# A change to a kernel

A Trainium2 kernel in raw Bass. Each change is traced through the code before it is run; then its result is given, and at the end why.

## The inputs

From the reference program:

~~~python
D_MODEL = 1024
BATCH = 1
SEQ = 512
DEPTH = 1
N_MIXERS = 2
RMS_EPS = 1e-6
MLA_HEADS = 8
QK_NOPE_DIM = 128
QK_ROPE_DIM = 64
V_HEAD_DIM = 128
Q_LORA_RANK = 384
KV_LORA_RANK = 256
ROPE_THETA = 10000.0
Q_BLOCK = 128
MLA_WIDTH = MLA_HEADS * V_HEAD_DIM
MLA_QK_DIM = QK_NOPE_DIM + QK_ROPE_DIM
MLA_IN_WIDTH = Q_LORA_RANK + KV_LORA_RANK + QK_ROPE_DIM + MLA_WIDTH
HYENA_WIDTH = D_MODEL
HYENA_ORDER = 2
SHORT_CONV = 3
POS_EMB_DIM = 33
POS_BANDS = (POS_EMB_DIM - 1) // 2
FILTER_HIDDEN = 64
N_DIRS = 2
DECAY_TARGET = 1e-2
FAST_DECAY_PCT = 0.3
SLOW_DECAY_PCT = 1.5
MIN_DECAY = math.log(DECAY_TARGET) / SLOW_DECAY_PCT
MAX_DECAY = math.log(DECAY_TARGET) / FAST_DECAY_PCT
FILTER_OUT_GAIN = 0.05
HYENA_IN_WIDTH = (HYENA_ORDER + 1) * HYENA_WIDTH + HYENA_WIDTH
GLA_HEADS = 4
GLA_DK = D_MODEL // 2
GLA_DV = D_MODEL
GLA_GATE_RANK = 16
GLA_TAU = 16.0
GLA_CHUNK = 64
DSA_HEADS = 8
DSA_HEAD_DIM = 128
DSA_LATENT = 256
IDX_HEADS = 8
IDX_DIM = 64
DSA_TOPK = 256
def setup_inputs(seed=0):
    out = dict(first_inputs(seed))
    for name, value in second_inputs(seed + 1).items():
        if name != "x":
            out[name + "_2"] = value
    return out
def setup_inputs(seed=0):
    import zlib
    import numpy as np
    out = dict(_drawn_inputs(seed))
    spreads = {}
    factors = {'l0_norm': 8.0,
     'l0_q_norm': 8.0,
     'l0_kv_norm': 8.0,
     'final_norm': 10.643,
     'gla_w_gate_up_2': 3.104,
     'gla_b_gate_2': 8.0,
     'gla_norm_g_2': 19.182,
     'dsa_kv_norm_g_2': 4.52,
     'norm2_g_2': 8.96}
    for name, (base, spread) in spreads.items():
        noise = np.random.default_rng([zlib.crc32(name.encode()), seed]).standard_normal(out[name].shape)
        drawn = base * np.exp(spread * noise) if base else spread * noise
        out[name] = __import__('jax').numpy.asarray(drawn.astype(out[name].dtype))
    for name, factor in factors.items():
        out[name] = (out[name] * factor).astype(out[name].dtype)
    return out
~~~

## The kernel

This version passes the check below. Parts that the changes do not touch are left out, as marked.

~~~python
from contextlib import ExitStack
import numpy as np
import concourse.bass as bass
from concourse import mybir
F32 = mybir.dt.float32
F32R = mybir.dt.float32r
U32 = mybir.dt.uint32
ALU = mybir.AluOpType
ACT = mybir.ActivationFunctionType
AXX = mybir.AxisListType.X
P = 128
T = 512
# ... lines 13 to 29 left out
GLA_STEPS = [("project", 0), ("project", 1), ("mix", 0), ("project", 2), ("mix", 1), ("project", 3), ("mix", 2),
             ("mix", 3)]
VEC = {}
# ... lines 33 to 42 left out
PLAN = ([("l0_in", i, ITEM) for i in range(7)]
        + [(name, i, n) for i in range(4) for name, n in (("l0_uq", 1152), ("l0_ukv", 1024))]
        + [("l0_out", i, ITEM) for i in range(4)] + [("w_small", None, 1024)]
        + [item for n, (what, h) in enumerate(GLA_STEPS)
           for item in [("w_gla", 3 * h + j, ITEM) for j in (range(2) if what == "project" else (2,))]
# ... lines 48 to 53 left out
IT = {}
for _i, (_name, _k, _) in enumerate(PLAN):
    IT[_name, _k] = _i
# ... lines 57 to 63 left out
    def of(self, step):
        self.n += self.by
        if self.counting:
            assert step not in self.at, step
            self.at[step] = self.n
        assert self.at[step] == self.n, step
        return self.sem
# ... lines 71 to 77 left out
    def wait_ge(self, *steps):
        for sem, value in steps:
            if self.passed.get(sem.name, 0) < value:
                self.passed[sem.name] = value
                self.engine.wait_ge(sem, value)
class Counted:
    def then_inc(self, sem, by=1):
        return self
    def matmul(self, *args, **kwargs):
        return self
    def wait_ge(self, *args):
        return self
# ... lines 90 to 94 left out
        self.free, self.of = free, {}
    def fill(self, q, step):
        b, emptied = self.free.pop(0)
        self.of[step] = b
        for sig, name in emptied:
            q.wait_ge(sig[name])
        return b
    def give(self, step, *emptied):
        self.free.append((self.of[step], emptied))
# ... lines 104 to 125 left out
def build(nc, ins, out):
    ctx = ExitStack()
    with ctx:
# ... lines 129 to 145 left out
        yhl = low.enter_context(nc.sbuf_tensor("yhl", [P, 8192], F32R))
# ... lines 147 to 151 left out
        l0_banks, mla_banks, out_banks, gla_banks, sel_banks = (Banks(free) for _ in range(5))
        dsa_banks, mix_banks, pq_banks, u_banks, v_banks = (Banks(free) for _ in range(5))
# ... lines 154 to 158 left out
        def V(name, j):
            o, _ = VEC[name]
# ... lines 161 to 169 left out
        X, Y = Parts(xhl, 4096), Parts(yhl, 4096)
# ... lines 171 to 189 left out
        pe_sel, act_sel, dve_sel, pool_sel = (sig(n) for n in ("pe_sel", "act_sel", "dve_sel", "pool_sel"))
# ... lines 191 to 197 left out
        spent = {}
# ... lines 199 to 204 left out
        def before(i, half):
            if TURN[i] < 2:
                return ()
            s, step = spent[SPLIT[TURN[i] - 2], half]
            return (s[step],)
        def by_half(i):
            name, k, _ = PLAN[i]
            return name not in ("l0_uq", "l0_ukv", "w_small") and not (name == "w_gla" and k % 3 == 1)
        def load_raw(e, q, i):
            name, k, _ = PLAN[i]
# ... lines 215 to 220 left out
        def split_hi(e, q, i, halves=(0, 1)):
            (hi, _), src, n = hi_lo(i), raw_at(i), PLAN[i][2] // 2
            for half in halves:
                q.wait_ge(in_first["half"] if i + half == 0 else in_raw[i % NR][i], *before(i, half))
                s = slice(half * n, half * n + n)
                e.activation(hi[:, s], src[:, s], ACT.Copy).then_inc(act_hi.of((i, half)))
        def split_lo(e, q, i, halves=(0, 1)):
            (hi, lo), src, n = hi_lo(i), raw_at(i), PLAN[i][2] // 2
            for half in halves:
                s = slice(half * n, half * n + n)
                q.wait_ge(in_first["half"] if i + half == 0 else in_raw[i % NR][i], act_hi[i, half], *before(i, half))
                e.tensor_tensor(lo[:, s], src[:, s], F(hi[:, s]), ALU.subtract).then_inc(dve_lo.of((i, half)))
        def mm3(e, q, o, a, b, ready, nk, ks=None):
            for k in ks or range(nk):
                q.wait_ge(*ready(k))
# ... lines 236 to 243 left out
        def project(e, q, b, i, c, src, ready, nk=8, width=256):
            half = c if by_half(i) else 1
            q.wait_ge(act_hi[i, half], dve_lo[i, half])
            return mm3(e, q, b, chunk(i, c, width), src, ready, nk)
        def square_sums(e, q, b, g, src, first):
            q.wait_ge(in_cst["cst"])
            for qt in range(NT):
                m = mul(e, b[:, 4 * g + qt:4 * g + qt + 1], src[:, qt * P:(qt + 1) * P], ones[:, 0:1],
# ... lines 252 to 263 left out
        def copy(e, dst, src):
            return e.activation(dst, src, ACT.Copy)
# ... lines 266 to 269 left out
        ada_w = [loc(1024) for _ in range(3)]
# ... lines 271 to 309 left out
        def tensor_l0(e, q):
            for ch in range(14):
                i = IT["l0_in", ch // 2]
                b = l0_banks.fill(q, ("in", ch))
                project(e, q, b, i, ch % 2, X, x_ready).then_inc(pe_l0.of(("in", ch)))
                spent[i, ch % 2] = pe_l0, ("in", ch)
# ... lines 316 to 345 left out
        def scalar_l0(e, q):
            e.dma_start(vec[:, :], ins["vecs"]).then_inc(in_vec.of("vec"), 16)
            split_hi(e, q, 0, (0,))
            for k in range(8):
                q.wait_ge(dve_l0["x gain", k])
                copy(e, X(k)[0], l0_xn[k % 2]).then_inc(act_l0.of(("x", k)))
                if k == 1:
                    split_hi(e, q, 0, (1,))
# ... lines 354 to 358 left out
            split_hi(e, q, 1)
            q.wait_ge(in_c["l0"])
            e.activation(silc, silc, ACT.Silu).then_inc(act_l0.of("silc"))
            for ch in range(14):
                if ch > 1:
                    split_hi(e, q, ch // 2 + 1, (ch % 2,))
# ... lines 365 to 394 left out
            split_hi(e, q, 8)
        def vector_l0(e, q):
            e.memset(eps, EPS).then_inc(dve_l0.of("eps"))
            q.wait_ge(in_vec["vec"])
            for k in range(8):
# ... lines 400 to 403 left out
                if k == 0:
                    split_lo(e, q, 0, (0,))
                q.wait_ge(act_l0["x", k], dve_l0["x gain", k])
                hi, lo = X(k)
                e.tensor_tensor(lo, l0_xn[k % 2], F(hi), ALU.subtract).then_inc(dve_l0.of(("x", k)))
                if k == 3:
                    split_lo(e, q, 0, (1,))
            split_lo(e, q, 1)
            for ch in range(14):
                if ch > 1:
                    split_lo(e, q, ch // 2 + 1, (ch % 2,))
# ... lines 415 to 463 left out
            split_lo(e, q, 8)
            o, _ = VEC["b_ada_2"]
# ... lines 466 to 479 left out
        mla_p = [[loc(T) for _ in range(2)] for _ in range(NT)]
        mla_pt = loc(4 * T)
        mla_ptv = mla_pt.rearrange("p (c q) -> p c q", c=4)
        mla_st = [loc(4) for _ in range(8)]
# ... lines 484 to 495 left out
        def tensor_mla(e, q):
            def head(hd):
                j, pair = hd % 2, hd // 2
                iq, ikv = IT["l0_uq", pair], IT["l0_ukv", pair]
                if j == 0:
                    b = mla_banks.fill(q, ("qp", hd))
                    project(e, q, b, iq, 2, CQ, c_ready, 3, 384).then_inc(pe_mla.of(("qp", hd)))
                    mla_banks.give(("qp", hd), (act_mla, ("qp", hd)))
                b = mla_banks.fill(q, ("q", hd))
                project(e, q, b, iq, j, CQ, c_ready, 3, 384).then_inc(pe_mla.of(("q", hd)))
# ... lines 506 to 511 left out
                else:
                    spent[iq, 0] = spent[iq, 1] = pe_mla, ("q", hd)
                b = mla_banks.fill(q, ("k", hd))
                project(e, q, b, ikv, j, CK, kv_ready, 2, 512).then_inc(pe_mla.of(("k", hd)))
                mla_banks.give(("k", hd), (dve_mla, ("k", hd)))
                if j == 1:
                    spent[ikv, 0] = spent[ikv, 1] = pe_mla, ("k", hd)
# ... lines 519 to 578 left out
        def scalar_mla(e, q):
# ... lines 580 to 613 left out
            for hd in range(H + 1):
# ... lines 615 to 624 left out
                elif hd + 1 < H:
                    split_hi(e, q, 9 + hd)
                    split_hi(e, q, 10 + hd)
        def vector_mla(e, q):
# ... lines 629 to 693 left out
            for hd in range(H + 1):
# ... lines 695 to 704 left out
                elif hd + 1 < H:
                    split_lo(e, q, 9 + hd)
                    split_lo(e, q, 10 + hd)
# ... lines 708 to 713 left out
        def xm_ready(k):
# ... lines 715 to 721 left out
        def tensor_out(e, q):
            for m in range(8):
# ... lines 724 to 727 left out
                else:
                    b = out_banks.fill(q, ("out", m))
                    project(e, q, b, i, c, Y0, og_ready).then_inc(pe_out.of(("out", m)))
                out_banks.give(("out", m), (dve_out, ("x2", m)))
                spent[i, c] = pe_out, ("out", m)
# ... lines 733 to 742 left out
        def scalar_out(e, q):
# ... lines 744 to 748 left out
            for m in range(8):
                if m > 1:
                    split_hi(e, q, IT["l0_out", m // 2] + 1, (m % 2,))
# ... lines 752 to 764 left out
        def modulate_act(e, q, act, dve, shift, x_spent, last=None):
            for k in range(8):
                t = out_part[k % 4]
                q.wait_ge(dve["gain", k], x_spent)
                e.activation(X(k)[0], t, ACT.Identity, bias=AD(shift, k)).then_inc(act.of(("x", k)))
# ... lines 770 to 772 left out
        def modulate_dve(e, q, act, dve, shift, R, last=None):
            q.wait_ge(dve["mod"])
            for k in range(10):
# ... lines 776 to 782 left out
                if k >= 2:
                    hi, lo = X(k - 2)
# ... lines 785 to 787 left out
        def vector_out(e, q):
# ... lines 789 to 793 left out
            for m in range(8):
                if m > 1:
                    split_lo(e, q, IT["l0_out", m // 2] + 1, (m % 2,))
# ... lines 797 to 808 left out
            split_lo(e, q, 20)
# ... lines 810 to 826 left out
        gla_sets = [tuple(loc(T) for _ in range(5)) + (loc(1024),) for _ in range(2)]
        gla_at = [loc(T), loc(T)]
        loc2 = Local(L2)
        S = [loc2(256) for _ in range(7)]
        la_c = la.rearrange("p (c i) -> p c i", c=8)
        def y_ready(k):
# ... lines 833 to 855 left out
        def act_gla_first(e, q, h):
            for half in range(2):
                q.wait_ge(dve_gla["normed", h, half])
                copy(e, Y(2 * h + half)[0], gla_sets[h % 2][(4, 2)[half]]).then_inc(act_gla.of(("y", 2 * h + half)))
# ... lines 860 to 878 left out
        def dve_gla_second(e, q, h):
            for half in range(2):
                hi, lo = Y(2 * h + half)
                q.wait_ge(act_gla["y", 2 * h + half], dve_gla["normed", h, half])
                e.tensor_tensor(lo, gla_sets[h % 2][(4, 2)[half]], F(hi), ALU.subtract).then_inc(dve_gla.of(("y", 2 * h + half)))
        def tensor_gla(e, q):
            i = IT["w_small", None]
            b = gla_banks.fill(q, "small")
            project(e, q, b, i, 0, X, xm_ready, 8, 128).then_inc(pe_gla.of("small"))
            gla_banks.give("small", (act_gla, "ik"))
            spent[i, 0] = spent[i, 1] = pe_gla, "small"
# ... lines 890 to 895 left out
            def first(h):
                i = IT["w_gla", 3 * h]
                for c, name in ((0, "q"), (1, "k")):
                    b = gla_banks.fill(q, (name, h))
                    project(e, q, b, i, c, X, xm_ready).then_inc(pe_gla.of((name, h)))
# ... lines 901 to 903 left out
                spent[i, 0], spent[i, 1] = (pe_gla, ("q", h)), (pe_gla, ("k", h))
# ... lines 905 to 911 left out
                for half in range(2):
                    b = gla_banks.fill(q, ("v", h, half))
                    for qt in (2 * half, 2 * half + 1):
                        for k in range(8):
                            m = mul3(e, b[:, qt % 2 * 256:(qt % 2 + 1) * 256], X(k, qt * P, (qt + 1) * P),
                                     (hi[:, k * 256:(k + 1) * 256], lo[:, k * 256:(k + 1) * 256]), qt % 2 == 0 and k == 0)
                    m.then_inc(pe_gla.of(("v", h, half)))
                    gla_banks.give(("v", h, half), (act_gla, ("v", h, half)))
                spent[i, 0] = spent[i, 1] = pe_gla, ("v", h, 1)
            def mix(h):
                E1, E2, E3, kd, ke, vtok = gla_sets[h % 2]
                atv = gla_at[h % 2].rearrange("p (t q) -> p t q", t=4)
                i = IT["w_gla", 3 * h + 2]
                b = gla_banks.fill(q, ("ke", h))
                q.wait_ge(dve_gla["k end", h])
                for c in range(4):
                    m = e.transpose(b[:, c * P:(c + 1) * P], E3[:, c * P:(c + 1) * P], ident)
                m.then_inc(pe_gla.of(("ke", h)))
                gla_banks.give(("ke", h), (act_gla, ("ke", h)))
                b = gla_banks.fill(q, ("at", h))
                for c in range(4):
                    s = slice(c * P, (c + 1) * P)
                    m = mul(e, b[:, s], E2[:, s], kd[:, s], c == 0)
                m.then_inc(pe_gla.of(("at", h)))
                gla_banks.give(("at", h), (act_gla, ("at", h, 1)))
                if h == 3:
                    gla_sums(e, q, 2)
                b = gla_banks.fill(q, ("r", h, 0))
                project(e, q, b, i, 0, X, xm_ready).then_inc(pe_gla.of(("r", h, 0)))
                gla_banks.give(("r", h, 0), (act_gla, ("r", h, 0)))
                if h == 3:
                    gla_root(e, q, 2)
                q.wait_ge(act_gla["ke", h], act_gla["v", h, 1])
                for n in range(4):
                    gla_banks.fill(q, ("u", h, n))
                for c in range(7):
                    o = 256 * (c // 2 % 2)
                    rows = slice(64 * (c % 2), 64 * (c % 2) + 64)
                    mul(e, gla_banks.of["u", h, c % 2 + 2 * (c // 4)][:, o:o + 256], ke[rows, (c // 2) * P:(c // 2 + 1) * P],
                        vtok[rows, (c // 2) * 256:(c // 2 + 1) * 256], o == 0).then_inc(pe_gla.of(("u", h, c)))
                for n in range(4):
                    gla_banks.give(("u", h, n), (dve_gla, ("state", h, 6)))
                b = gla_banks.fill(q, ("r", h, 1))
                project(e, q, b, i, 1, X, xm_ready).then_inc(pe_gla.of(("r", h, 1)))
                gla_banks.give(("r", h, 1), (act_gla, ("r", h, 1)))
                spent[i, 0], spent[i, 1] = (pe_gla, ("r", h, 0)), (pe_gla, ("r", h, 1))
                for half in range(2):
                    b = gla_banks.fill(q, ("o", h, half))
                    q.wait_ge(pool_gla["at", h])
                    for c in range(4):
                        mul(e, b[:, c * P:(c + 1) * P], vtok[:, c * 256 + half * P:c * 256 + (half + 1) * P], atv[:, c, :],
                            c == 0)
                    for c in range(1, 8):
                        q.wait_ge(dve_gla["state", h, c - 1])
                        m = mul(e, b[:, c * 64:(c + 1) * 64], S[c - 1][:, half * P:(half + 1) * P],
                                kd[:, c * 64:(c + 1) * 64], False, c == 7)
                    m.then_inc(pe_gla.of(("o", h, half)))
                for half in range(2):
                    gla_banks.give(("o", h, half), (dve_gla, ("gated", h, half)))
            for what, h in GLA_STEPS:
                if what == "project":
                    first(h)
                else:
                    mix(h)
        def scalar_gla(e, q):
            split_hi(e, q, 20)
            q.wait_ge(pe_gla["small"])
            copy(e, glow[64:96, :], gla_banks.of["small"][64:96, :]).then_inc(act_gla.of("glow"))
            copy(e, ik[0:64, :], gla_banks.of["small"][0:64, :]).then_inc(act_gla.of("ik"))
            q.wait_ge(pe_gla["iw"])
            e.activation(iw.rearrange("p (t h) -> p t h", t=4),
                         gla_banks.of["iw"][:, 0:P].rearrange("p (t h) -> p t h", t=4)[:, :, 16:24], ACT.Copy,
                         scale=8.0 ** -0.5).then_inc(act_gla.of("iw"))
            q.wait_ge(in_c["gla"])
            e.activation(gla_silc, gla_silc, ACT.Silu).then_inc(act_gla.of("silc"))
            def first(h):
                E1, E2, E3, kd, ke, vtok = gla_sets[h % 2]
                split_hi(e, q, IT["w_gla", 3 * h] + 1)
# ... lines 990 to 995 stand in the diff
                e.activation(E1, E1, ACT.Exp, scale=-1.0).then_inc(act_gla.of(("exp", h)))
                q.wait_ge(act_gla["exp", h])
                e.activation(E1, E1, ACT.Ln, bias=1.0).then_inc(act_gla.of(("ln", h)))
                q.wait_ge(dve_gla["la", h])
                e.activation(E1, la, ACT.Exp, scale=1.0 / 16).then_inc(act_gla.of(("decay", h)))
# ... lines 1001 to 1007 stand in the diff
            def mix(h):
                E1, E2, E3, kd, ke, vtok = gla_sets[h % 2]
                atv = gla_at[h % 2].rearrange("p (t q) -> p t q", t=4)
                q.wait_ge(pe_gla["ke", h])
                copy(e, ke, gla_banks.of["ke", h]).then_inc(act_gla.of(("ke", h)))
                q.wait_ge(pe_gla["at", h], pool_gla["zeros"])
                if h >= 2:
                    q.wait_ge(pe_gla["o", h - 2, 1])
                bv = gla_banks.of["at", h].rearrange("p (t q) -> p t q", t=4)
                for n in range(2):
                    s = slice(64 * n, 64 * n + 64)
                    copy(e, atv[s, :, s], bv[s, :, s]).then_inc(act_gla.of(("at", h, n)))
                if h == 3:
                    act_gla_root(e, q, 2)
                split_hi(e, q, IT["w_gla", 3 * h + 2] + 3)
                if h == 3:
                    act_gla_first(e, q, 2)
                for n, dst in ((0, ke), (1, E3)):
                    q.wait_ge(pe_gla["r", h, n], pe_gla["u", h, 6])
                    e.activation(dst, gla_banks.of["r", h, n], ACT.Silu).then_inc(act_gla.of(("r", h, n)))
                for half in range(2):
                    q.wait_ge(pe_gla["o", h, 1])
                    e.activation(vtok[:, half * T:(half + 1) * T], gla_banks.of["o", h, half], ACT.Square
                                 ).then_inc(act_gla.of(("square", h, half)))
                ready_root(e, q)
            for what, h in GLA_STEPS:
                if what == "project":
                    first(h)
                else:
                    mix(h)
        def vector_gla(e, q):
            q.wait_ge(in_rel["rel"])
            def first(h):
                E1, E2, E3, kd, ke, vtok = gla_sets[h % 2]
                split_lo(e, q, IT["w_gla", 3 * h] + 1)
                dve_gla_ada(e, q, IT["w_gla", 3 * h] + 2)
                if h >= 2:
                    dve_gla_recip(e, q, h - 2)
                dve_gla_ada(e, q, IT["w_gla", 3 * h] + 3)
                if h >= 2:
# ... lines 1048 to 1053 stand in the diff
                e.scalar_tensor_tensor(E2, E2, 0.0, E1, ALU.min, ALU.subtract).then_inc(dve_gla.of(("log", h)))
                q.wait_ge(dve_gla["log", h])
                if h > 0:
                    q.wait_ge(act_gla["grow", h - 1])
                e.tensor_tensor_scan(la, reset, E2, 0.0, ALU.mult, ALU.add).then_inc(dve_gla.of(("la", h)))
                q.wait_ge(dve_gla["la", h])
                e.tensor_tensor(E3.rearrange("p (c i) -> p c i", c=8), la_c[:, :, 63:64].broadcast_to([P, 8, 64]), la_c,
                                ALU.subtract).then_inc(dve_gla.of(("to end", h)))
                q.wait_ge(act_gla["decay", h], pe_gla["q", h])
                e.scalar_tensor_tensor(kd, gla_banks.of["q", h], 128.0 ** -0.5, E1, ALU.mult, ALU.mult
                                       ).then_inc(dve_gla.of(("kd", h)))
                q.wait_ge(act_gla["grow", h], pe_gla["k", h])
# ... lines 1066 to 1077 stand in the diff
                q.wait_ge(pe_gla["u", h, 6])
                if h > 0:
                    q.wait_ge(pe_gla["o", h - 1, 1])
                e.tensor_copy(S[0], gla_banks.of["u", h, 0][:, 0:256]).then_inc(dve_gla.of(("state", h, 0)))
                for c in range(1, 7):
                    o = 256 * (c // 2 % 2)
                    q.wait_ge(dve_gla["state", h, c - 1])
                    e.scalar_tensor_tensor(S[c], S[c - 1], E1[:, c * 64 + 63:c * 64 + 64],
                                           gla_banks.of["u", h, c % 2 + 2 * (c // 4)][:, o:o + 256], ALU.mult, ALU.add
                                           ).then_inc(dve_gla.of(("state", h, c)))
                if h == 3:
                    dve_gla_second(e, q, 2)
                dve_gla_ada(e, q, IT["w_gla", 3 * h + 2] + 2)
                for half in range(2):
                    g = (ke, E3)[half]
                    q.wait_ge(act_gla["square", h, half], act_gla["r", h, half])
                    e.tensor_tensor(g, gla_banks.of["o", h, half], g, ALU.mult).then_inc(dve_gla.of(("gated", h, half)))
            for what, h in GLA_STEPS:
                if what == "project":
                    first(h)
                else:
                    mix(h)
        def pool_gla_masks(e, q):
            q.wait_ge(pe_mla.all())
            for n, at in enumerate(gla_at):
                e.memset(at, 0.0).then_inc(pool_gla.of("zeros" if n else "zero"))
            for h in range(4):
                atv = gla_at[h % 2].rearrange("p (t q) -> p t q", t=4)
                q.wait_ge(act_gla["at", h, 1], pool_gla["zeros"])
                e.affine_select(out=atv, in_=atv, compare_op=ALU.is_ge, fill=0.0, base=0, pattern=[[0, 4], [1, 128]],
                                channel_multiplier=-1).then_inc(pool_gla.of(("at", h)))
        loc = Local(L, keep)
        ck, _ = loc(1024), loc(1536)
        iq = loc(4 * T)
        rl = [loc(T) for _ in range(3)]
        sel_tmp = loc(1024)
        sgs = [sel_tmp[:, 0:T], sel_tmp[:, T:2 * T]]
        m8 = loc(8)
        loc = Local(L, keep + 1024)
        Mb = loc(1280)
        mask = [Mb[:, 0:P], Mb[:, P:3 * P], Mb[:, 3 * P:6 * P], Mb[:, 6 * P:10 * P]]
        keep2 = loc.at
        uks = [ik, reset]
        def load_uk(e, q, hd):
            if hd >= 2:
                q.wait_ge(pe_dsa["v", hd - 2])
            e.dma_start(uks[hd % 2], ins["w_ukuv"][hd]).then_inc(in_uk[hd % 2].of(hd), 16)
        def sync_sel(e, q):
            load_ahead(e, q, 52, 57)
            q.wait_ge(pe_sel["index", 1, 7], dve_gla["la", 3])
            load_uk(e, q, 0)
            load_uk(e, q, 1)
            load_ahead(e, q, 58, 62)
        def tensor_sel(e, q):
            for c in range(4):
                i = IT["w_iq", c // 2]
                b = sel_banks.fill(q, ("iq", c))
                project(e, q, b, i, c % 2, X, xm_ready).then_inc(pe_sel.of(("iq", c)))
                if c < 2:
                    (gla_root if c else gla_sums)(e, q, 3)
                sel_banks.give(("iq", c), (act_sel, ("iq", c)))
                spent[i, c % 2] = pe_sel, ("iq", c)
            i = IT["w_dkv", 0]
            for c in range(2):
                b = sel_banks.fill(q, ("ck", c))
# ... lines 1143 to 1148 stand in the diff
                for hh in range(8):
                    rows = slice(64 * (hh % 2), 64 * (hh % 2) + 64)
                    at = hh // 2 * T + qt * P
                    b = sel_banks.fill(q, ("index", qt, hh))
                    mul(e, b[:, 0:n], iq[rows, at:at + P], ik[rows, 0:n], True, True).then_inc(pe_sel.of(("index", qt, hh)))
                    sel_banks.give(("index", qt, hh), (act_sel, ("index", qt, hh)))
                if qt == 3:
                    b = sel_banks.fill(q, "norm")
                    for c in range(2):
                        q.wait_ge(act_sel["square", c])
                        m = square_sums(e, q, b, 0, sel_tmp[:, c * T:(c + 1) * T], c == 0)
                    m.then_inc(pe_sel.of("sum"))
                elif qt == 2:
# ... lines 1162 to 1175 stand in the diff
                    split_hi(e, q, IT["w_iq", c // 2] + 1)
                if c == 0:
                    act_gla_root(e, q, 3)
                if c == 2:
                    act_gla_first(e, q, 3)
                q.wait_ge(pe_sel["iq", c], dve_gla["y", 5])
                copy(e, iq[:, c * T:(c + 1) * T], sel_banks.of["iq", c]).then_inc(act_sel.of(("iq", c)))
            split_hi(e, q, IT["w_dkv", 0] + 1)
            for c in range(2):
                q.wait_ge(pe_sel["ck", c])
                copy(e, ck[:, c * T:(c + 1) * T], sel_banks.of["ck", c]).then_inc(act_sel.of(("ck", c)))
            q.wait_ge(dve_gla["y", 7])
            for c in range(2):
                q.wait_ge(act_sel["ck", c])
                e.activation(sel_tmp[:, c * T:(c + 1) * T], ck[:, c * T:(c + 1) * T], ACT.Square
                             ).then_inc(act_sel.of(("square", c)))
            for j, (qt, hh) in enumerate((qt, hh) for qt in (3, 2, 1) for hh in range(8)):
                n = (qt + 1) * P
                if j == 8:
# ... lines 1195 to 1200 stand in the diff
                e.activation(rl[j % 3][:, 0:n], sel_banks.of["index", qt, hh][:, 0:n], ACT.Relu, scale=64.0 ** -0.5
# ... lines 1202 to 1208 stand in the diff
                    e.activation(sgs[m % 2], sel_banks.of["za", m], ACT.Sigmoid).then_inc(act_sel.of(("za", m)))
                split_hi(e, q, IT["w_ba", n] + 1)
        def vector_sel(e, q):
            for i in (IT["w_iq", 0], IT["w_iq", 1], IT["w_dkv", 0]):
                split_lo(e, q, i + 1)
                if i == IT["w_iq", 0]:
                    dve_gla_recip(e, q, 3)
                    dve_gla_normed(e, q, 3)
                    dve_gla_second(e, q, 3)
            j = 0
            for qt in (3, 2, 1):
                n, acc = (qt + 1) * P, mask[qt]
                for hh in range(8):
                    r, w = rl[j % 3][:, 0:n], iw[:, 8 * qt + hh:8 * qt + hh + 1]
                    j += 1
                    q.wait_ge(act_sel["index", qt, hh])
                    if hh == 0:
                        e.tensor_scalar(acc, r, w, None, ALU.mult).then_inc(dve_sel.of(("index", qt, hh)))
                    else:
                        q.wait_ge(dve_sel["index", qt, hh - 1])
                        e.scalar_tensor_tensor(acc, r, w, acc, ALU.mult, ALU.add).then_inc(dve_sel.of(("index", qt, hh)))
                if qt == 3:
                    q.wait_ge(act_sel["root"])
                    e.reciprocal(stat_a[:, 0:4], stat_a[:, 0:4]).then_inc(dve_sel.of("recip"))
                if qt == 2:
                    q.wait_ge(pe_sel["root"])
                    for k in range(2):
                        c = ck[:, k * T:(k + 1) * T]
                        e.scalar_tensor_tensor(c, c, V("dsa_kv_norm_g_2", k), sel_banks.of["norm"], ALU.mult, ALU.mult
                                               ).then_inc(dve_sel.of(("ck", k)))
            def select():
                for qt in (3, 2, 1):
                    acc = mask[qt]
                    q.wait_ge(pool_sel["causal", qt])
                    for r in range(16):
                        e.max(m8, acc).then_inc(dve_sel.of(("top", qt, r)))
                        q.wait_ge(dve_sel["top", qt, r])
                        e.match_replace(acc, m8, acc, TAKEN).then_inc(dve_sel.of(("taken", qt, r)))
                        q.wait_ge(dve_sel["taken", qt, r])
                        yield
                    e.tensor_scalar(acc, acc, TAKEN, NEG, ALU.not_equal, ALU.mult).then_inc(dve_sel.of(("mask", qt)))
# ... lines 1250 to 1263 stand in the diff
        def pool_sel_masks(e, q):
            q.wait_ge(dve_sel["ck", 1], act_sel["ck", 1])
            e.memset(mask[0], 0.0).then_inc(pool_sel.of("zero"))
            q.wait_ge(pool_sel["zero"])
            e.affine_select(out=mask[0], in_=mask[0], compare_op=ALU.is_ge, fill=NEG, base=0, pattern=[[-1, P]],
                            channel_multiplier=1).then_inc(pool_sel.of("mask"))
            for qt in (3, 2, 1):
                own = mask[qt][:, qt * P:(qt + 1) * P]
                q.wait_ge(dve_sel["index", qt, 7])
                e.affine_select(out=own, in_=own, compare_op=ALU.is_ge, fill=FILL, base=0, pattern=[[-1, P]],
                                channel_multiplier=1).then_inc(pool_sel.of(("causal", qt)))
        loc = Local(L, keep2)
        dsa_p = [[loc((qt + 1) * P) for _ in range(2)] for qt in range(NT)]
        dsa_pt = loc(4 * T)
        dsa_ptv = dsa_pt.rearrange("p (c q) -> p c q", c=4)
        dsa_st = [loc(4) for _ in range(8)]
        qd = Local(L2)(1024)
        loc = Local(L, keep + 7176)
        kv = [loc(1024), loc(1024)]
        dsa_scale = 128.0 ** -0.5
        def sync_dsa(e, q):
            load_raw(e, q, IT["w_zb", 0])
            for hd in range(H):
                if hd + 2 < H:
                    load_uk(e, q, hd + 2)
                if hd in (1, 3, 7):
                    load_raw(e, q, IT["w_zb", 1 + hd // 2 - hd // 7])
        def tensor_dsa(e, q):
            def head(hd):
                c, uk = hd % 2, uks[hd % 2]
                i = IT["w_dq", hd // 2]
                b = dsa_banks.fill(q, ("q", hd))
                project(e, q, b, i, c, X, xm_ready).then_inc(pe_dsa.of(("q", hd)))
                dsa_banks.give(("q", hd), (act_dsa, ("q", hd)))
                spent[i, c] = pe_dsa, ("q", hd)
                b = dsa_banks.fill(q, ("k", hd))
                q.wait_ge(in_uk[c][hd])
                for k in range(2):
                    m = mul(e, b, uk[:, k * 256:k * 256 + P], ck[:, k * T:(k + 1) * T], k == 0, k == 1)
                m.then_inc(pe_dsa.of(("k", hd)))
                dsa_banks.give(("k", hd), (act_dsa, ("k", hd)))
                b = dsa_banks.fill(q, ("v", hd))
                for n in range(4):
                    for k in range(2):
                        m = mul(e, b[:, n * P:(n + 1) * P], ck[:, k * T + n * P:k * T + (n + 1) * P],
                                uk[:, k * 256 + P:k * 256 + 2 * P], n == 0 and k == 0)
                m.then_inc(pe_dsa.of(("v", hd)))
                dsa_banks.give(("v", hd), (act_dsa, ("v", hd)))
            def scores(hd):
                c, k = hd % 2, kv[hd % 2][:, 0:T]
                q.wait_ge(act_dsa["q", hd], act_dsa["k", hd])
                for qt in range(NT):
                    n = (qt + 1) * P
                    b = dsa_banks.fill(q, ("s", hd, qt))
                    mul(e, b[:, 0:n], qd[:, c * T + qt * P:c * T + (qt + 1) * P], k[:, 0:n], True, True
                        ).then_inc(pe_dsa.of(("s", hd, qt)))
                    dsa_banks.give(("s", hd, qt), (dve_dsa, ("s", hd, qt)))
            def flip(hd):
                for qt in range(NT):
                    b = dsa_banks.fill(q, ("pt", hd, qt))
                    q.wait_ge(dve_dsa["p", hd, qt])
                    p = dsa_p[qt][hd % 2]
                    for c in range(qt + 1):
                        m = e.transpose(b[:, c * P:(c + 1) * P], p[:, c * P:(c + 1) * P], ident)
                    m.then_inc(pe_dsa.of(("pt", hd, qt)))
                    dsa_banks.give(("pt", hd, qt), (dve_dsa if qt % 2 else act_dsa, ("pt", hd, qt)))
            def weigh(hd):
                v = kv[hd % 2][:, T:2 * T]
                b = dsa_banks.fill(q, ("o", hd))
                q.wait_ge(act_dsa["pt", hd, 2], dve_dsa["pt", hd, 3], act_dsa["v", hd])
                for c in range(4):
                    m = mul(e, b[:, c * P:T], v[:, c * P:(c + 1) * P], dsa_ptv[:, c, c * P:T], c == 0, c == 3)
                m.then_inc(pe_dsa.of(("o", hd)))
                dsa_banks.give(("o", hd), (dve_dsa, ("y", hd)))
            def open_zb(c):
                b = mix_banks.fill(q, ("zb", c))
                project(e, q, b, IT["w_zb", 0], c, X, xm_ready).then_inc(pe_dsa.of(("zb", c)))
                mix_banks.give(("zb", c), (act_mix, ("zb", c)))
                spent[IT["w_zb", 0], c] = pe_dsa, ("zb", c)
# ... lines 1343 to 1358 left out
        def scalar_dsa(e, q):
# ... lines 1360 to 1386 left out
            def finish(hd):
                q.wait_ge(pe_dsa["o", hd])
                copy(e, Y(hd)[0], dsa_banks.of["o", hd]).then_inc(act_dsa.of(("y", hd)))
            head(0)
            split_hi(e, q, IT["w_dq", 1])
            for hd in range(H + 1):
                if hd == H:
                    split_hi(e, q, IT["w_zb", 1])
                if hd > 0:
                    flip(hd - 1)
                if hd in (1, 3, 7):
                    split_hi(e, q, (IT["w_dq", 2], IT["w_dq", 3], None, IT["w_zb", 0])[hd // 2])
# ... lines 1399 to 1404 left out
        def vector_dsa(e, q):
# ... lines 1406 to 1432 left out
            def finish(hd):
                hi, lo = Y(hd)
                q.wait_ge(act_dsa["y", hd], pe_dsa["o", hd])
                e.tensor_tensor(lo, dsa_banks.of["o", hd], F(hi), ALU.subtract).then_inc(dve_dsa.of(("y", hd)))
            q.wait_ge(pe_sel.all(), act_sel.all(), pool_sel.all(), dve_sel["mask", 1], in_rel["rel"])
# ... lines 1438 to 1440 left out
            split_lo(e, q, IT["w_dq", 1])
            for hd in range(H + 1):
                if hd == H:
                    split_lo(e, q, IT["w_zb", 1])
                if hd > 0:
                    flip(hd - 1)
                if hd in (1, 3, 7):
                    split_lo(e, q, (IT["w_dq", 2], IT["w_dq", 3], None, IT["w_zb", 0])[hd // 2])
# ... lines 1449 to 1452 left out
            o, _ = VEC["b_ada_2"]
# ... lines 1454 to 1458 left out
        mix_sq = [loc(T) for _ in range(3)]
# ... lines 1460 to 1467 left out
        def tensor_mix(e, q):
            for name, src, ready, freed in (("zb", X, xm_ready, act_mix), ("bb", Y, yd_ready, dve_mix)):
                for m in range(8):
                    i = IT["w_" + name, m // 2]
                    if name == "bb" or m >= 2:
                        b = mix_banks.fill(q, (name, m))
                        project(e, q, b, i, m % 2, src, ready).then_inc(pe_mix.of((name, m)))
                        mix_banks.give((name, m), (freed, (name, m)))
                        spent[i, m % 2] = pe_mix, (name, m)
            for m in range(8):
                i = IT["w_out", m // 2]
                b = mix_banks.fill(q, ("out", m))
                project(e, q, b, i, m % 2, X, ym_ready).then_inc(pe_mix.of(("out", m)))
                mix_banks.give(("out", m), (dve_mix, ("x3", m)))
                spent[i, m % 2] = pe_mix, ("out", m)
# ... lines 1483 to 1492 left out
        def scalar_mix(e, q):
            q.wait_ge(pe_dsa.all(), dve_dsa.all())
            for m in range(8):
                if m > 1:
                    split_hi(e, q, IT["w_zb", m // 2] + 1, (m % 2,))
                q.wait_ge(pe_dsa["zb", m] if m < 2 else pe_mix["zb", m])
                e.activation(G[:, m * T:(m + 1) * T], mix_banks.of["zb", m], ACT.Sigmoid).then_inc(act_mix.of(("zb", m)))
            for m in range(8):
                split_hi(e, q, IT["w_bb", m // 2] + 1, (m % 2,))
                q.wait_ge(dve_mix["ym sum", m], pe_mix["zb", 7])
                copy(e, X(m)[0], YM[:, m * T:(m + 1) * T]).then_inc(act_mix.of(("ym", m)))
            for m in range(8):
                split_hi(e, q, IT["w_out", m // 2] + 1, (m % 2,))
# ... lines 1506 to 1513 left out
        def vector_mix(e, q):
            q.wait_ge(pe_dsa.all(), act_dsa.all())
            for m in range(2, 8, 2):
                split_lo(e, q, IT["w_zb", m // 2] + 1)
            for m in range(8):
                g, y = G[:, m * T:(m + 1) * T], YM[:, m * T:(m + 1) * T]
                split_lo(e, q, IT["w_bb", m // 2] + 1, (m % 2,))
# ... lines 1521 to 1524 left out
                hi, lo = X(m)
# ... lines 1526 to 1528 left out
            for m in range(8):
                split_lo(e, q, IT["w_out", m // 2] + 1, (m % 2,))
# ... lines 1531 to 1589 left out
        def tensor_pq(e, q):
            for h in range(9):
                if h < 8:
                    i = IT["w_pq", h]
                    for c in range(2):
                        b = pq_banks.fill(q, ("q", h, c))
                        if h + c == 0:
                            flat = [pq_banks.fill(q, ("h", n)) for n in range(2)]
                            q.wait_ge(act_hi[i, c], dve_lo[i, c])
                            for k in range(8):
                                q.wait_ge(*xe_ready(k))
                                m = mul3(e, b, chunk(i, c)(k), X(k), k == 0, k == 7)
# ... lines 1602 to 1608 left out
                        else:
                            project(e, q, b, i, c, X, xe_ready).then_inc(pe_pq.of(("q", h, c)))
                        pq_banks.give(("q", h, c), (act_pq, ("q", h, c)))
                        spent[i, c] = pe_pq, ("q", h, c)
# ... lines 1613 to 1623 left out
        def scalar_pq(e, q):
# ... lines 1625 to 1627 left out
            for h in range(9):
                if h < 8:
                    for c in range(2):
                        split_hi(e, q, IT["w_pq", h] + 1, (c,))
# ... lines 1632 to 1642 left out
        def vector_pq(e, q):
            q.wait_ge(act_mix.all())
            for h in range(9):
                if h < 8:
                    split_lo(e, q, IT["w_pq", h] + 1)
# ... lines 1648 to 1655 left out
        def in_turn(choose, spread):
            for _ in range(3 + 2 * CHOICE):
                next(choose)
                yield
            for _ in range(2 * CHOICE):
# ... lines 1661 to 1668 left out
        def pe_choose(e, q):
            for _ in range(3):
# ... lines 1671 to 1693 left out
        def act_choose(e, q):
            for _ in range(3):
# ... lines 1696 to 1734 left out
        def dve_spread(e, q):
# ... lines 1736 to 1743 left out
            for _ in range(3):
# ... lines 1745 to 1852 left out
        def dve_rows(e, q):
# ... lines 1854 to 1859 left out
            for _ in range(4):
# ... lines 1861 to 1884 left out
        def tensor_u(e, q):
            chosen = in_turn(pe_choose(e, q), pe_spread(e, q))
            for g in range(NG):
                if g == NG - 2:
                    for _ in chosen:
                        pass
                for n in range(4):
# ... lines 1892 to 1895 left out
                    for k in range(8):
                        m = mul3(e, b[:, 0:TD], at(k), X(k, 0, TD), k == 0, k == 7)
# ... lines 1898 to 1901 left out
                    spent[i, bb] = pe_u, ("h", g, n)
                    next(chosen, None)
        def scalar_u(e, q):
# ... lines 1905 to 1915 left out
            for g in range(NG):
                if g == NG - 2:
                    for _ in chosen:
                        pass
                for n in range(4):
                    i, bb = IT["U", 2 * g + n // 2], n % 2
                    split_hi(e, q, i + 1, (bb,))
# ... lines 1923 to 1929 left out
        def vector_u(e, q, rows):
            chosen, v, taken = in_turn(dve_choose(e, q), dve_spread(e, q)), dve_gated(e, q, 0), 0
            for g in range(NG):
                if g == NG - 2:
                    for _ in chosen:
                        pass
                for n in range(4):
                    i, bb = IT["U", 2 * g + n // 2], n % 2
                    next(chosen, None)
                    split_lo(e, q, i + 1, (bb,))
# ... lines 1940 to 1945 left out
            for _ in v:
# ... lines 1947 to 2000 left out
        def tensor_v(e, q):
# ... lines 2002 to 2006 left out
            for g in range(NG):
                for m in range(8):
# ... lines 2009 to 2017 left out
                    spent[i, half] = pe_v, ("y", g, m)
# ... lines 2019 to 2035 left out
        def scalar_v(e, q):
            for g in range(NG):
# ... lines 2038 to 2040 left out
                for m in range(8):
                    i = IT["V", 2 * g + m // 4]
                    if m % 2 == 0 and i + 1 < len(PLAN):
                        split_hi(e, q, i + 1, (m % 4 // 2,))
# ... lines 2045 to 2058 left out
        def vector_v(e, q, rows):
            for g in range(NG):
                v = dve_gated(e, q, g + 1) if g + 1 < NG else iter(())
                for m in range(8):
                    i = IT["V", 2 * g + m // 4]
                    if m % 2 == 0 and i + 1 < len(PLAN):
                        split_lo(e, q, i + 1, (m % 4 // 2,))
# ... lines 2066 to 2146 left out
        def _(e):
            tensor_program(e)
        @block.scalar
        def _(e):
            scalar_program(e)
        @block.vector
        def _(e):
            vector_program(e)
        @block.gpsimd
        def _(e):
            gpsimd_program(e)
        @block.sync
        def _(e):
            sync_program(e)
_INS = ["xT", "consts", "vecs", "rope", "gate_up", "skT", "l0_in", "l0_uq", "l0_ukv", "l0_out", "w_ada", "c_rows", "w_small",
        "w_gla", "w_za", "w_ba", "w_dkv", "w_iq", "w_dq", "w_ukuv", "w_zb", "w_bb", "w_out", "w_pq", "U", "V",
        "U_rows", "V_rows"]
def layouts(inputs):
# ... lines 2165 to 2204 left out
    gq, gk, gv, gr, glow, dq, dkv, iq, ik, iw, za, zb = (
# ... lines 2206 to 2213 left out
    r["w_gla"] = cols(w, ch)
    r["w_gla"][1::3] = r["w_gla"][1::3].reshape(4, P, 2, 8, P).transpose(0, 1, 3, 2, 4).reshape(4, P, 2048)
    for name, at, n in (("w_za", za, 1024), ("w_zb", zb, 1024), ("w_dkv", dkv, 256), ("w_iq", iq, 512),
# ... lines 2217 to 2239 left out
~~~

## The check

Each version is built for the chip and then run in the instruction-level simulator with its race detector on. The run must end, and the outputs must be finite and agree with the reference within bounds. A version can fail by a data race, a semaphore race, a deadlock, NaN or inf, wrong values, a read of memory that it has not written, or a refusal by the build. The simulator fills memory that was never written with NaN and refuses most reads of bytes that still belong to an earlier tile. The race detector takes semaphore waits and drains, with what follows from them, as order. Queue order serves between TensorE's matmuls and transposes, except in the row-tile case below; on another engine it does not order a compute instruction's write after an earlier compute instruction's read, whatever the distance. It also counts as data races, when nothing orders them, two engines on one PSUM bank and 32-partition quadrant, reads included; two matmuls from different row tiles of one tiling mode into one bank and quadrant; and two Pool instructions in which different Q7 cores both read or both write the same 16 partitions, the cores being counted from each operand's start partition. A wait on an engine's compute instruction covers its earlier compute instructions. Most reads of SBUF or PSUM bytes last written under another tensor's name are refused, padding included.

## Change 1, to the kernel above

~~~diff
--- before.py
+++ after.py
@@ -990,6 +990,7 @@
                 if h >= 2:
                     act_gla_root(e, q, h - 2)
                     act_gla_first(e, q, h - 2)
+                split_hi(e, q, IT["w_gla", 3 * h] + 4)
                 q.wait_ge(dve_gla["z", h])
                 e.activation(E1, E2, ACT.Abs).then_inc(act_gla.of(("abs", h)))
                 q.wait_ge(act_gla["abs", h])
@@ -1001,7 +1002,6 @@
                 e.activation(E2, la, ACT.Exp, scale=-1.0 / 16).then_inc(act_gla.of(("grow", h)))
                 q.wait_ge(dve_gla["to end", h])
                 e.activation(E3, E3, ACT.Exp, scale=1.0 / 16).then_inc(act_gla.of(("end", h)))
-                split_hi(e, q, IT["w_gla", 3 * h] + 4)
                 for half in range(2):
                     q.wait_ge(pe_gla["v", h, half])
                     copy(e, vtok[:, half * T:(half + 1) * T], gla_banks.of["v", h, half]).then_inc(act_gla.of(("v", h, half)))
@@ -1048,6 +1048,7 @@
                     dve_gla_normed(e, q, h - 2)
                 q.wait_ge(pe_gla["z", h])
                 e.tensor_scalar(E2, gla_banks.of["z", h], V("gla_b_gate_2", h), None, ALU.add).then_inc(dve_gla.of(("z", h)))
+                split_lo(e, q, IT["w_gla", 3 * h] + 4)
                 if h >= 2:
                     dve_gla_second(e, q, h - 2)
                 q.wait_ge(act_gla["ln", h])
@@ -1066,12 +1067,11 @@
                 e.tensor_tensor(E2, gla_banks.of["k", h], E2, ALU.mult).then_inc(dve_gla.of(("k inverse", h)))
                 q.wait_ge(act_gla["end", h])
                 e.tensor_tensor(E3, gla_banks.of["k", h], E3, ALU.mult).then_inc(dve_gla.of(("k end", h)))
-                split_lo(e, q, IT["w_gla", 3 * h] + 4)
             def mix(h):
                 E1, E2, E3, kd, ke, vtok = gla_sets[h % 2]
-                split_lo(e, q, IT["w_gla", 3 * h + 2] + 3)
                 if h == 3:
                     dve_gla_recip(e, q, 2)
+                split_lo(e, q, IT["w_gla", 3 * h + 2] + 3)
                 dve_gla_ada(e, q, IT["w_gla", 3 * h + 2] + 1)
                 if h == 3:
                     dve_gla_normed(e, q, 2)
@@ -1143,6 +1143,13 @@
                 project(e, q, b, i, c, X, xm_ready).then_inc(pe_sel.of(("ck", c)))
                 sel_banks.give(("ck", c), (act_sel, ("ck", c)))
             spent[i, 0], spent[i, 1] = (pe_sel, ("ck", 0)), (pe_sel, ("ck", 1))
+            def gate_a(name, m):
+                src, ready = (X, xm_ready) if name == "za" else (Y, y_ready)
+                i = IT["w_" + name, m // 2]
+                b = sel_banks.fill(q, (name, m))
+                project(e, q, b, i, m % 2, src, ready).then_inc(pe_sel.of((name, m)))
+                sel_banks.give((name, m), (act_sel if name == "za" else dve_sel, (name, m)))
+                spent[i, m % 2] = pe_sel, (name, m)
             q.wait_ge(act_sel["iq", 3], in_ik["ik"])
             for qt in range(NT - 1, 0, -1):
                 n = (qt + 1) * P
@@ -1162,14 +1169,12 @@
                     q.wait_ge(dve_sel["recip"])
                     spread(e, q, sel_banks.of["norm"], stat_a, 0).then_inc(pe_sel.of("root"))
                     sel_banks.give("norm", (dve_sel, ("ck", 1)))
+                    gate_a("za", 0)
             for n in range(4):
-                for name, src, ready in (("za", X, xm_ready), ("ba", Y, y_ready)):
-                    i = IT["w_" + name, n]
+                for name in ("za", "ba"):
                     for m in (2 * n, 2 * n + 1):
-                        b = sel_banks.fill(q, (name, m))
-                        project(e, q, b, i, m % 2, src, ready).then_inc(pe_sel.of((name, m)))
-                        sel_banks.give((name, m), (act_sel if name == "za" else dve_sel, (name, m)))
-                        spent[i, m % 2] = pe_sel, (name, m)
+                        if (name, m) != ("za", 0):
+                            gate_a(name, m)
         def scalar_sel(e, q):
             for c in range(4):
                 if c % 2 == 0:
@@ -1195,6 +1200,9 @@
                     ready_root(e, q)
                     q.wait_ge(pe_sel["sum"])
                     root(e, q, stat_a[:, 0:4], sel_banks.of["norm"][:, 0:4], 256).then_inc(act_sel.of("root"))
+                if j == 16:
+                    q.wait_ge(pe_sel["za", 0])
+                    e.activation(sgs[0], sel_banks.of["za", 0], ACT.Sigmoid).then_inc(act_sel.of(("za", 0)))
                 q.wait_ge(pe_sel["index", qt, hh])
                 if j >= 3:
                     q.wait_ge(dve_sel["index", 3 - (j - 3) // 8, (j - 3) % 8])
@@ -1202,7 +1210,7 @@
                              ).then_inc(act_sel.of(("index", qt, hh)))
             for n in range(4):
                 split_hi(e, q, IT["w_za", n] + 1)
-                for m in (2 * n, 2 * n + 1):
+                for m in (2 * n, 2 * n + 1) if n else (1,):
                     q.wait_ge(pe_sel["za", m])
                     if m >= 2:
                         q.wait_ge(dve_sel["ba", m - 2])
@@ -1250,14 +1258,14 @@
             picks = select()
             for n in range(4):
                 split_lo(e, q, IT["w_za", n] + 1)
-                for _ in range(8):
+                for _ in range((6, 7, 8, 8)[n]):
                     next(picks, None)
                 split_lo(e, q, IT["w_ba", n] + 1)
                 for m in (2 * n, 2 * n + 1):
                     q.wait_ge(pe_sel["ba", m], act_sel["za", m])
                     e.tensor_tensor(YM[:, m * T:(m + 1) * T], sel_banks.of["ba", m], sgs[m % 2], ALU.mult
                                     ).then_inc(dve_sel.of(("ba", m)))
-                    for _ in range(4):
+                    for _ in range((3, 3, 4, 4)[n]):
                         next(picks, None)
             for _ in picks:
                 pass
~~~

### Trace

1. Hunks in order.
 - Scalar GLA `first(h)`: `split_hi(IT["w_gla", 3*h] + 4)` moves from after "end" to before the `dve_gla["z", h]` wait. It touches hi buffers, `act_hi`, `in_raw`, `spent`.
 - Vector GLA `first(h)`: the matching `split_lo` moves from after "k end" to after "z", before `dve_gla_second`. It touches lo buffers and `dve_lo`.
 - Vector `mix(h)`: `split_lo(... + 3)` goes behind `dve_gla_recip(e, q, 2)`, which runs only at h == 3.
 - Tensor sel: `gate_a` is factored out. za 0 is issued after the qt == 2 scores and the later loop skips it, touching one PSUM bank, `pe_sel`, `spent`.
 - Scalar sel: za 0's Sigmoid into `sgs[0]` moves to j == 16, and the n = 0 loop becomes `(1,)`.
 - Vector sel: the counts of `next(picks)` change.

2. Item numbers. l0_in is 0..6, uq/ukv 7..14, l0_out 15..18, w_small 19, and w_gla 0 is 20, as `split_hi(e, q, 20)` confirms. Part of PLAN is left out, but the calls `dve_gla_ada(IT+2)`, `(IT+3)` in `first` and `(+1)`, `(+2)` in `mix` fit two ada items after each group. Project 0 then starts at 20, project 1 at 24, mix 0 at 28, project 2 at 31, mix 1 at 35, project 3 at 38, mix 2 at 42, mix 3 at 45, w_iq at 48. `+4` gives 24, 28, 35, 42 and `+3` gives 31, 38, 45, 48, so every item is split once. The order of splits on each engine is unchanged, so the counts in `act_hi` and `dve_lo` stay the same.

3. Could the earlier `split_hi` overwrite live weights? Item 24 uses the buffer of the item two turns back, 20. `before(i, half)` waits `spent[20, 0]` = ("q", 0) and `spent[20, 1]` = ("k", 0). For h = 3, item 42 waits q 3 and k 3. These are attached to the last matmuls of the projections, and the waits travel inside the moved call. `split_lo` carries the same waits plus `act_hi[i, half]`. No overwrite follows.

4. Could the new position deadlock in `first`? h = 0: scalar waits q 0 and k 0; PE needs item 20, split earlier on both engines, and a bank. Neither needs Abs 0. DVE issues z 0 and then waits `act_hi[24]`; scalar issues that split without needing z 0. Then Abs waits z 0, already issued. The ring is open.
 h = 2: scalar runs split 32, root 0, first 0, split 35, Abs. DVE runs split 32, ada, recip 0, ada, normed 0, z 2, split_lo 35, second 0. `split_hi(35)` waits q 2 and k 2, whose weights (31) were split in `mix(0)`. Scalar's `act_gla_first` already waits normed 0, which DVE reaches before its new wait. `dve_gla_second` waits act y, issued by scalar before split 35. h = 3 has the same shape with 38 and 42.
 PE's lines around z are left out; the printed ones issue q and k first in `first`.

5. Could raw loading starve the earlier split? Item IT+4 needs its raw slot, so item IT+4-NR must be consumed. IT+2 and IT+3 are consumed by `dve_gla_ada` ahead of z, and IT+1 is split ahead of both. For any ring of two or more slots the freeing work precedes the new place on both engines. The sync program for this phase is left out.

6. Which waits went with the block removed from the end of `first`? After "k end", DVE goes to `first(h+1)` or `mix(h)`. Consumers there hold their own waits: state 0 waits `pe_gla["u", h, 6]`, `la` waits grow h-1. On scalar, the copy to `vtok` follows "end" and waits `pe_gla["v", h, half]`. PE issues that after q and k, so the dropped waits are covered.
 Around the insertion on DVE, z writes E2, the split touches raw/hi/lo, and second reads sets 4 and 2. The "log" op reads E2 after `act_gla["ln", h]`, which follows Abs, which waited z. "to end" overwrites E3 after `dve_gla["la", h]`, so DVE's earlier read of E3 in second is done; scalar's read of it was awaited by second through act y. Ordered.

7. Does recip before split_lo(48) close a cycle at h == 3? Recip 2 needs scalar's root 2, which comes after the ke and at copies and needs PE's `gla_sums(e, q, 2)`. PE reaches that after ke 3 ("k end" 3, already issued) and at 3. The square inputs came from scalar `mix(2)`. Nothing there needs `dve_lo[48]`, an item PE first uses in `tensor_sel`. Does recip lean on the old split's wait for its input? Its body is left out, but `dve_gla_recip(e, q, h - 2)` in `first` runs after a split that scalar issues ahead of the root, so such a wait could never have served it there. The new place is earlier for PE's `gla_root`, and no cycle appears.

8. za 0's operands. It uses item 51 (w_za 0), half 0. `split_hi(IT["w_dkv", 0] + 1)` runs ahead of the score activations, and the DVE loop over w_iq 0, 1 and w_dkv splits 51 ahead of its scores. `X` is still what `tensor_dsa` reads later, so it is intact. `i` and `b` are local to `gate_a`; the index loop uses neither of its own across the call.

9. Banks for za 0. The free list is FIFO, with norm held through qt == 2. At za 0 the head is a bank given by an index step, whose emptying is an `act_sel["index", ...]` with j at most 15. Scalar issues all of those before its wait at j == 16. The qt == 1 fills then reach norm's bank (needs dve ck 1) and possibly za 0's (needs act za 0). DVE issues ck 1 once PE's root is done, after its qt == 2 scores, and none of this needs qt == 1. Scalar's wait for za 0 needs recip (DVE, end of qt == 3) and root, both behind it. No deadlock.
 Row tiles: index matmuls use 64-row tiles and za 0 all 128 rows. The PSUM page of the Trainium skill warns about different row tiles and two engines in one bank. Each refill here waits for the last read of the bank, itself after the previous matmul, so neither clash arises.

10. `sgs[0]` is `sel_tmp[:, 0:T]`, which held square 0. Is PE still reading it at j == 16? Scalar waited `pe_sel["sum"]` at j == 8, and `pe_sel["za", 0]` is later again. That closes both the PE read and scalar's own earlier square write. `rl` and `Mb` occupy other offsets. DVE ba 0 waits `act_sel["za", 0]`, and za 2 waits `dve_sel["ba", 0]` before rewriting the half. The conditional parses as `((2n, 2n+1) if n else (1,))`, so za 0 is counted once and za 1 follows. Split 53 waits za 0 and za 1, both issued without it.

11. Picks. 48 yields plus a tail. New steps: 6+6, 7+6, 8+8, 8+8 = 57, still past 48, and `for _ in picks` drains any rest. Each step's waits are inside `select`; "causal" depends on DVE's scores, already issued. The `dve_sel` counts are re-recorded by step, so ba and mask waits follow.

12. Weighing. No fault was met. The riskiest new access is the Sigmoid into `sgs[0]` among the scores, closed by `q.wait_ge(pe_sel["sum"])` and `q.wait_ge(pe_sel["za", 0])`. What remains uncertain is the unprinted sync and bank lines. The forecast is that the version should pass.

Verdict before the run: it passes the check (chance of passing: 89 in 100).

### Result

The version passed the check. It also gave the right result on a Trainium2 chip.

## Why change 1 passed

A near version deadlocked:

~~~text
DeadlockException: Deadlock detected!
simulate(): machine quiescent with 9 timeline(s) still parked — deadlock:
  Core 0: ACT waits for PE, PE waits for ACT.
  Core 0: ACT is stuck at I-13218 (EventSemaphore, just before kernel.py:1206): pe_sel (Sem149) is 32 and must be >= 33. PE I-2838 (Matmult, kernel.py:115) would add 1, but PE is stuck at it; 15 more instructions would add to it.
  Core 0: PE is stuck at I-2838 (Matmult, kernel.py:115): act_sel (Sem150) is 32 and must be >= 34. ACT I-13219 (Activation, kernel.py:1206) would add 1, but comes 1 instruction after I-13218, where ACT is stuck; 8 more instructions would add to it.
[cut]
~~~

From that version to this one:

~~~diff
--- before.py
+++ after.py
@@ -1201,4 +1201,7 @@
                     q.wait_ge(pe_sel["sum"])
                     root(e, q, stat_a[:, 0:4], sel_banks.of["norm"][:, 0:4], 256).then_inc(act_sel.of("root"))
+                if j == 16:
+                    q.wait_ge(pe_sel["za", 0])
+                    e.activation(sgs[0], sel_banks.of["za", 0], ACT.Sigmoid).then_inc(act_sel.of(("za", 0)))
                 q.wait_ge(pe_sel["index", qt, hh])
                 if j >= 3:
@@ -1208,5 +1211,5 @@
             for n in range(4):
                 split_hi(e, q, IT["w_za", n] + 1)
-                for m in (2 * n, 2 * n + 1):
+                for m in (2 * n, 2 * n + 1) if n else (1,):
                     q.wait_ge(pe_sel["za", m])
                     if m >= 2:
~~~

The place most likely to break is za 0's PSUM bank. PE now runs `gate_a("za", 0)` after the qt == 2 scores, and `sel_banks.give` frees its bank only by `act_sel["za", 0]`. `fill` takes banks in order and queues their waits, so PE blocks if the freeing activation stands behind scores that PE has not issued.

The near version left that Sigmoid behind all 24 score activations. Its message fits the counts. `pe_sel` 32 is index (1, 6): iq 4, ck 2, scores 8, sum, scores 8, root, za 0 make 25, plus seven. `act_sel` 32 is j == 22: iq 4, ck 2, square 2, scores 8, root, scores 8 make 25, plus seven. ACT waits for `pe_sel` 33, index (1, 7). PE, about to issue it, waits for 34, which in that order is za 0, behind score 33. So index (1, 7) was given za 0's bank, the eighth fill after it, as eight banks in rotation would give (the list of banks is left out).

The `if j == 16:` block moves the Sigmoid to count 26, ahead of every qt == 1 score. It waits only for `pe_sel["za", 0]`, 25, which PE issues before those scores. `if n else (1,)` keeps za 0 from running twice. The rule comes from the code's in-order queues and the message.

The trace in hindsight. Step 6 has one slip: it sends DVE from `first(h)` to `first(h+1)` or `mix(h)`, but by `GLA_STEPS` `first(0)` is followed by `first(1)` and every later `first(h)` by `mix(h - 1)`; the waits that it names are in the code all the same, so its conclusion stands. Step 9 decided it: it saw that a qt == 1 fill may reach za 0's bank and that scalar's wait at j == 16 needs nothing from qt == 1. Its "possibly za 0's" can be made exact: the near run pins it to index (1, 7). Recounts agree: items 24, 28, 35, 42 and 31, 38, 45, 48; picks 12 + 13 + 16 + 16 = 57 against 48 yields. Step 2 rested partly on left-out PLAN lines, step 4 on unseen z lines, step 5 on the sync program, and step 7 on the unseen body of `dve_gla_recip`; the pass settles those doubts for the simulator, and the chip run separately gave the right result.

To carry over. When a product is issued earlier on PE and its bank returns to an in-order pool, count the fills until that bank comes round, and check that the activation freeing it stands on its own queue ahead of any work waiting for the fill that reuses it.
